# A change to a kernel

A Trainium2 kernel in Tile. Each change is traced through the code before it is run; then its result is given, and at the end why.

## The inputs

From the reference program:

~~~python
D_MODEL = 1024
BATCH = 1
SEQ = 1024
DEPTH = 1
GRID_W = 64
CTX_LEN = 256
EPS = 1e-6
DA_HEADS = 4
DA_D = 64
DA_DV = 2 * DA_D
ROPE_AXIS_DIM = DA_D // 2
ROPE_THETA = 10000.0
Q_BLOCK = 128
GDN_HEADS = 4
GDN_DK = 128
GDN_DV = 128
CONV_K = 3
CHUNK = 64
N_EXPERTS = 16
EXPERT_FF = 1024
CAP_FACTOR = 2
DA_QK = DA_HEADS * 2 * DA_D
DA_V = DA_HEADS * DA_DV
GDN_QK = GDN_HEADS * GDN_DK
GDN_V = GDN_HEADS * GDN_DV
GDN_QKV = 2 * GDN_QK + GDN_V
GDN_AB = 2 * 2 * GDN_HEADS
D_MIX = DA_V + GDN_V
IN_SPLIT_POINTS = (DA_QK, 2 * DA_QK, 2 * DA_QK + DA_V, 2 * DA_QK + DA_V + GDN_QKV, 2 * DA_QK + DA_V + GDN_QKV + GDN_V)
IN_COLS = 2 * DA_QK + DA_V + GDN_QKV + GDN_V + GDN_AB
SSM_WIDTH = D_MODEL // 2
SSM_GROUP = 16
SSM_GROUPS = SSM_WIDTH // SSM_GROUP
SSM_STATE = 64
N_HEADS = 8
HEAD_DIM = 64
ATTN_WIDTH = N_HEADS * HEAD_DIM
KV_DIM = HEAD_DIM
IDX_HEADS = 4
IDX_DIM = 64
INDEX_TOPK = 256
N_BRANCH = 2
D_FF = -(-8 * D_MODEL // (3 * 256)) * 256
RMS_EPS = 1e-6
DT_MIN = 1e-3
def setup_inputs(seed=0):
    out = dict(first_inputs(seed))
    for name, value in second_inputs(seed + 1).items():
        if name != "x":
            out[name + "_2"] = value
    return out
def setup_inputs(seed=0):
    import zlib
    import numpy as np
    out = dict(_drawn_inputs(seed))
    spreads = {}
    factors = {'b_mod': 3.756,
     'norm1_g': 3.579,
     'gdn_norm_g': 4.614,
     'lam_q1': 6.201,
     'lam_k1': 2.882,
     'lam_q2': 8.0,
     'lam_k2': 5.76,
     'da_subln_g': 4.333,
     'norm2_g': 4.183,
     'norm1_g_2': 5.786,
     'A_re_2': 64.0,
     'A_im_2': 33.184,
     'log_dt_2': 35.656,
     'B_re_2': 47.48,
     'B_im_2': 47.736,
     'C_re_2': 45.928,
     'C_im_2': 47.12,
     'b_glu_2': 48.995,
     'q_norm_g_2': 8.0,
     'k_norm_g_2': 8.0,
     'idx_k_norm_g_2': 8.0,
     'norm2_g_2': 3.576}
    for name, (base, spread) in spreads.items():
        noise = np.random.default_rng([zlib.crc32(name.encode()), seed]).standard_normal(out[name].shape)
        drawn = base * np.exp(spread * noise) if base else spread * noise
        out[name] = jnp.asarray(drawn.astype(out[name].dtype))
    for name, factor in factors.items():
        out[name] = (out[name] * factor).astype(out[name].dtype)
    return out
~~~

## The kernel

This version passes the check below. Parts that the changes do not touch are left out, as marked.

~~~python
import math
from contextlib import ExitStack
import numpy as np
import concourse.bass as bass
import concourse.tile as tile
from concourse import mybir
from concourse.masks import make_identity
F32 = mybir.dt.float32
F32R = mybir.dt.float32r
BF = mybir.dt.bfloat16
I32 = mybir.dt.int32
U32 = mybir.dt.uint32
# ... lines 13 to 15 left out
PSUM = bass.MemoryType.PSUM
DRAM = bass.MemoryType.DRAM
D = 1024
L = 1024
# ... lines 20 to 24 left out
class Ctx:
    def __init__(self, tc, I, out):
        self.tc, self.nc, self.I, self.out = tc, tc.nc, I, out
        self.pjb = None
        self.sub = self.nc.vector.tensor_sub
    def pool(self, es, name, bufs=1, space=None, side=None):
# ... lines 31 to 36 left out
    def mm(self, out, lhsT, rhs, start, stop):
        self.nc.tensor.matmul(out, lhsT, rhs, start=start, stop=stop, skip_group_check=True)
    def mm3(self, out, a, b, start, stop):
        self.mm(out, a[0], b[0], start, False)
        self.mm(out, a[0], b[1], False, False)
        self.mm(out, a[1], b[0], False, stop)
    def split(self, h, l, src):
        self.nc.scalar.activation(h, src, AF.Copy)
        self.nc.vector.tensor_sub(l, src, h.bitcast(F32))
    def wunit(self, src, kt, n):
        nc = self.nc
        raw = self.wraw.tile([128, kt, n], F32, name="wraw")
        nc.sync.dma_start(raw, src)
        h = self.wh.tile([128, kt, n], F32R, name="wh")
        l = self.wh.tile([128, kt, n], F32R, name="wl")
        nc.scalar.activation(h, raw, AF.Copy)
        self.sub(l, raw, h.bitcast(F32))
        return h, l
    def wblock(self, w, c0, n, per=4):
# ... lines 56 to 64 left out
    def rstd(self, pool, out, ss, n, width, scale, eps=EPS):
        t = pool.tile([128, n], F32, name="rstd_t")
        self.nc.vector.tensor_scalar(t, ss, scale, eps, op0=ALU.mult, op1=ALU.add)
        self.nc.gpsimd.tensor_tensor(out, t, self.mhalf[:, 0:1].to_broadcast([128, n]), op=ALU.pow)
def setup(K, cst):
    nc, I = K.nc, K.I
    K.ident = cst.tile([128, 128], F32, name="ident")
    make_identity(nc, K.ident)
    K.mhalf = cst.tile([128, 1], F32, name="mhalf")
    nc.vector.memset(K.mhalf, -0.5)
    K.ones = cst.tile([128, 128], F32, name="ones")
    nc.vector.memset(K.ones, 1.0)
    K.epsc = cst.tile([128, 1], F32, name="epsc")
    nc.vector.memset(K.epsc, EPS)
    K.iotap = cst.tile([128, 1], F32, name="iotap")
    nc.gpsimd.iota(K.iotap, pattern=[[0, 1]], base=0, channel_multiplier=1, allow_small_or_imprecise_dtypes=True)
    K.iota1 = cst.tile([128, 128], F32, name="iota1")
    nc.gpsimd.iota(K.iota1, pattern=[[1, 128]], base=1, channel_multiplier=0, allow_small_or_imprecise_dtypes=True)
    st = cst.tile([128, 128], F32, name="vecstage")
    nc.gpsimd.memset(st, 0.0)
    K.col = {}
# ... lines 86 to 90 left out
        K.col[name] = (r, n)
# ... lines 92 to 95 left out
        K.col[name] = (r, 8)
        r += 8
    K.nrows = r
# ... lines 99 to 101 left out
        K.col[name] = (r, 1)
        r += 1
    assert r <= 128
    K.vst = st
    K.vec = cst.tile([128, 128], F32, name="vec")
def vcol(K, name, i=0, n=1):
    r, _ = K.col[name]
    return K.vec[:, r + i:r + i + n]
def mod_set(K, s, ps, modsb, tag):
    nc = K.nc
    q = ps.tile([128, 512], F32, name="modps", tag=tag)
    for k in range(8):
        for h in range(2):
# ... lines 115 to 118 left out
            for i in range(2):
                j = 2 * h + i
                K.mm(q[32 * j:32 * j + 32, :], K.sct[:, k, :], w[:, i * 512:(i + 1) * 512], k == 0, k == 7)
    nc.scalar.activation(modsb, q, AF.Copy)
def stage_norm1(K, cst, hp):
    nc, I, tc = K.nc, K.I, K.tc
    K.hh = hp.tile([128, 8, NT], F32R, name="hh")
    K.hl = hp.tile([128, 8, NT], F32R, name="hl")
    with ExitStack() as s:
        wk = K.pool(s, "n1w", 2)
# ... lines 129 to 133 left out
        K.sct = cst.tile([128, 8, 32], F32, name="sct")
# ... lines 135 to 143 left out
        S = cst.tile([128, 2, 8], F32, name="modS")
        B = cst.tile([128, 2, 8], F32, name="modB")
        mv = mt.rearrange("p b (j r) -> p j b r", r=32)
        for c in range(2):
            nc.vector.tensor_add(md[:, c, :].rearrange("p (j b) -> p j b", b=4), mv[:, :, :, c],
                                 vcol(K, "b_mod", 0, 16).rearrange("p (j b) -> p j b", b=4))
            nc.vector.scalar_tensor_tensor(S[:, c, :], md[:, c, 8:16], 1.0, vcol(K, "norm1_g", 0, 8),
                                           op0=ALU.add, op1=ALU.mult)
            nc.vector.tensor_copy(B[:, c, :], md[:, c, 0:8])
        for c0, n in CHUNKS:
            xs = []
            for t in range(c0 // 128, (c0 + n) // 128):
# ... lines 156 to 164 left out
                xs.append(x)
            cc = 1 if c0 == 0 else 0
            for k in range(8):
# ... lines 168 to 171 left out
                nc.scalar.activation(ht[:, :n], tp[:, :n], AF.Identity, bias=B[:, cc, k:k + 1], scale=S[:, cc, k:k + 1])
# ... lines 173 to 181 left out
def proj_N(K, ps, w, t, n):
    q = ps.tile([128, 512], F32, name="pj", bufs=K.pjb)
    s = slice(t * 128, (t + 1) * 128)
# ... lines 185 to 187 left out
def bc4(ap):
    return ap.unsqueeze(2).to_broadcast([128, 4, 128])
def gdn_scalars(K, gs, wk, ps, w):
    nc, I = K.nc, K.I
# ... lines 192 to 204 left out
    nc.scalar.activation(e, e, AF.Exp, scale=-1.0)
# ... lines 206 to 210 left out
    K.g = g
    tp = K.ga.tile([128, 512], F32, name="ga")
# ... lines 213 to 215 left out
    K.tri = []
    for d in range(2):
# ... lines 218 to 222 left out
        K.tri.append(m)
    cp = K.ga.tile([128, 512], F32, name="ga")
    G = cp[:, 0:80].rearrange("p (t c) -> p t c", c=8)
    for d in range(2):
        K.mm(cp[:, 40 * d:40 * d + 40], K.tri[d], g[:, :, 4 * d:4 * d + 4], True, True)
    K.mm(cp[:, 80:160], K.ones, g[:, :, 0:8], True, True)
    G = gs.tile([128, 2, 10, 4], F32, name="G")
    GL = gs.tile([128, 2, 10, 4], F32, name="GL")
    nc.vector.tensor_copy(G, cp[:, 0:80].rearrange("p (d t c) -> p d t c", d=2, c=4))
    nc.vector.tensor_copy(GL, cp[:, 80:160].rearrange("p (t d c) -> p d t c", d=2, c=4))
    K.nG = gs.tile([128, 2, 10, 4], F32, name="nG")
    nc.vector.tensor_scalar(K.nG, G, -1.0, None, op0=ALU.mult)
    K.nGb = gs.tile([128, 2, 10, 4], F32, name="nGb")
    for d in range(2):
        nc.vector.tensor_add(K.nGb[:, d], K.nG[:, d], g[:, :, 8 + 4 * d:12 + 4 * d])
    K.rq = gs.tile([128, 8, 4], F32, name="rq")
    K.identr = gs.tile([128, 128], F32R, name="identr")
    nc.vector.tensor_copy(K.identr, K.ident)
    K.mask = []
    for d in range(2):
# ... lines 243 to 245 left out
        K.mask.append(m.rearrange("p h i -> p (h i)"))
    kds = gs.tile([128, 2, 10, 4], F32, name="kds")
    nc.vector.tensor_sub(kds, GL, G)
    nc.scalar.activation(kds, kds, AF.Exp)
    nc.scalar.activation(G, G, AF.Exp)
# ... lines 251 to 254 left out
    K.eG, K.glb, K.kds, K.beta = G, GL, kds, beta
def gdn_conv(K, wk, ps, w, blk, dst):
    nc = K.nc
    for h in range(4):
# ... lines 259 to 263 left out
        for c0, n in (LAT if blk == 0 else CHUNKS):
            q = proj_T(K, ps, w, h * 128, 128, c0, n)
            o = c0 + (1 if c0 < LC else 2)
            nc.scalar.activation(raw[:, o:o + n], q[:, :n], AF.Copy)
# ... lines 268 to 273 left out
        nc.scalar.activation(o, raw[:, s + 1:s + 1 + N], AF.Copy, scale=cw[1])
# ... lines 275 to 289 left out
def gdn_prep(K, wk, t):
    nc = K.nc
    s = slice(t * 128, (t + 1) * 128)
    lat = t >= 2
    kr = wk.tile([128, 4, 128], F32, name="kr", bufs=2)
    vt = wk.tile([128, 4, 128], F32, name="vt")
    nc.sync.dma_start(kr, K.kTd[:, :, s])
    nc.sync.dma_start(vt, K.vTd[:, :, s])
    tp = K.ga.tile([128, 4, 128], F32, name="ga")
    for h in range(4):
        nc.tensor.transpose(tp[:, h], kr[:, h], K.ident)
# ... lines 301 to 303 left out
    kn = wk.tile([128, 4, 128], F32, name="kn", bufs=2)
    nc.vector.tensor_mul(kn, tp, bc4(rk))
    nc.sync.dma_start(K.ktk[t], kn)
    tp = K.ga.tile([128, 4, 128], F32, name="ga")
    for h in range(4):
        nc.tensor.transpose(tp[:, h], kn[:, h], K.ident)
    kt = wk.tile([128, 4, 128], F32, name="kt", bufs=2)
    nc.scalar.activation(kt, tp, AF.Copy)
    tp = K.ga.tile([128, 4, 128], F32, name="ga")
    for h in range(4):
        nc.tensor.transpose(tp[:, h], vt[:, h], K.ident)
    vn = wk.tile([128, 4, 128], F32, name="vn")
    nc.scalar.activation(vn, tp, AF.Copy)
    nc.sync.dma_start(K.vtk[t], vn)
    kk = K.ga.tile([128, 4, 128], F32, name="ga")
    for h in range(4):
        K.mm(kk[:, h], kt[:, h], kt[:, h], True, True)
    kks = wk.tile([128, 4, 128], F32, name="kks", bufs=2)
    nc.scalar.activation(kks, kk, AF.Copy)
    if lat:
        qt = wk.tile([128, 4, 128], F32, name="qt", bufs=2)
        nc.sync.dma_start(qt, K.qTd[:, :, (t - 2) * 128:(t - 1) * 128])
        tp = K.ga.tile([128, 4, 128], F32, name="ga")
# ... lines 327 to 330 left out
        qk = K.ga.tile([128, 4, 128], F32, name="ga")
        for h in range(4):
            K.mm(qk[:, h], kt[:, h], qt[:, h], True, True)
        qks = wk.tile([128, 4, 128], F32, name="qks", bufs=2)
        nc.scalar.activation(qks, qk, AF.Copy)
    for d in range(2):
        gr = K.ga.tile([128, 4, 128], F32, name="ga")
        for h in range(4):
            K.mm(gr[:, h], K.g[:, t, 4 * d + h:4 * d + h + 1].to_broadcast([128, 128]), K.tri[d], h == 0, True)
        if lat:
            eg = wk.tile([128, 4, 128], F32, name="eg", bufs=2)
            nc.scalar.activation(eg, gr, AF.Exp)
            nc.gpsimd.tensor_mul(eg, eg, qt)
            nc.sync.dma_start(K.Qd[d, t - 2], eg)
        K.mm(gr.rearrange("p h i -> p (h i)"), K.identr, K.mask[d], False, True)
        e1 = wk.tile([128, 4, 128], F32, name="e1", bufs=2)
        if lat:
            for h in range(4):
                nc.scalar.activation(e1[:, h], gr[:, h], AF.Exp, bias=K.nG[:, d, t, h:h + 1])
            nc.vector.tensor_mul(e1, e1, qks)
            nc.sync.dma_start(K.Qk[d, t - 2], e1)
            e1 = wk.tile([128, 4, 128], F32, name="e1", bufs=2)
        for h in range(4):
            nc.scalar.activation(e1[:, h], gr[:, h], AF.Exp, bias=K.nGb[:, d, t, h:h + 1])
        nc.vector.tensor_mul(e1, e1, kks)
        nc.sync.dma_start(K.Ad[d, t].rearrange("h j i -> j h i"), e1)
def gdn_invert(K, wk, t0s, nt):
    nc = K.nc
    nu = nt * 4
    a = wk.tile([128, 32, 32], F32, name="ia")
    if nu < 16:
        nc.gpsimd.memset(a, 0.0)
    for d in range(2):
        for b in range(4):
            p0 = d * 64 + b * 16
            for i in range(nt):
                t = t0s[d] + i
                nc.sync.dma_start(a[p0 + i * 4:p0 + i * 4 + 4], K.Ad[d, t, :, b * 32:(b + 1) * 32, b * 32:(b + 1) * 32])
    m = wk.tile([128, 32, 32], F32, name="im")
    nc.vector.tensor_scalar(m[0:64], a[0:64], -1.0, None, op0=ALU.mult)
    nc.vector.tensor_scalar(m[64:128], a[64:128].rearrange("p j i -> p i j"), -1.0, None, op0=ALU.mult)
    x = wk.tile([128, 32, 32], F32, name="ix")
    nc.gpsimd.memset(x, 0.0)
    nc.gpsimd.memset(x.rearrange("p j i -> p (j i)")[:, 0:1024:33], 1.0)
    tmp = a
    for j in range(31, 0, -1):
        w = 32 - j
        nc.vector.tensor_mul(tmp[:, 0:j, 0:w], m[:, 0:j, j:j + 1].to_broadcast([128, j, w]),
                             x[:, j:j + 1, j:32].to_broadcast([128, j, w]))
        nc.vector.tensor_add(x[:, 0:j, j:32], x[:, 0:j, j:32], tmp[:, 0:j, 0:w])
    xt = m
    nc.vector.tensor_copy(xt, x.rearrange("p j i -> p i j"))
    for d in range(2):
        for b in range(4):
            p0 = d * 64 + b * 16
            for i in range(nt):
                t = t0s[d] + i
                sl = (d, t, slice(0, 4), slice(b * 32, (b + 1) * 32), slice(b * 32, (b + 1) * 32))
# ... lines 389 to 436 stand in the diff
    nc = K.nc
    lat = t >= 2
    last = (t == 9) if d == 0 else (t == 2)
    X = wk.tile([128, 4, 128], F32, name="sX", bufs=2)
    k = wk.tile([128, 4, 128], F32, name="sk", bufs=2)
    v = wk.tile([128, 4, 128], F32, name="sv", bufs=2)
    nc.sync.dma_start(X, K.Xm[d, t])
    nc.sync.dma_start(v, K.vtk[t])
    nc.sync.dma_start(k, K.ktk[t])
    if lat:
        qd = wk.tile([128, 4, 128], F32, name="sqd", bufs=2)
        aq = wk.tile([128, 4, 128], F32, name="saq", bufs=2)
        nc.sync.dma_start(qd, K.Qd[d, t - 2])
        nc.sync.dma_start(aq, K.Qk[d, t - 2])
    S = K.S[d]
    pu = K.ga.tile([128, 4, 128], F32, name="ga")
    if S is not None:
        wt = wk.tile([128, 4, 128], F32, name="swt", bufs=2)
        nc.sync.dma_start(wt, K.Wm[d, t])
    for h in range(4):
        K.mm(pu[:, h], X[:, h], v[:, h], h == 0, S is None)
    if S is not None:
        for h in range(4):
            K.mm(pu[:, h], wt[:, h], S[:, h], False, True)
    u = wk.tile([128, 4, 128], F32, name="u", bufs=2)
    nc.vector.tensor_mul(u, pu, bc4(K.beta[:, d, t, :]))
    if not last:
        kd = wk.tile([128, 4, 128], F32, name="kd")
        nc.gpsimd.tensor_mul(kd, k, bc4(K.kds[:, d, t, :]))
        pS = K.ga.tile([128, 4, 128], F32, name="ga")
        for h in range(4):
            K.mm(pS[:, h], kd[:, h], u[:, h], True, True)
        S2 = wk.tile([128, 4, 128], F32, name=f"S{d}")
        if S is None:
            nc.scalar.activation(S2, pS, AF.Copy)
        else:
            tS = wk.tile([128, 4, 128], F32, name="tS")
            nc.gpsimd.tensor_mul(tS, S, bc4(K.glb[:, d, t, :]))
            nc.vector.tensor_add(S2, tS, pS)
        K.S[d] = S2
    if lat:
        po = K.ga.tile([128, 4, 128], F32, name="ga")
        for h in range(4):
            K.mm(po[:, h], qd[:, h], S[:, h], h == 0, False)
        for h in range(4):
            K.mm(po[:, h], aq[:, h], u[:, h], False, True)
        if first:
            o = wk.tile([128, 4, 128], F32, name="ogs")
            nc.scalar.activation(o, po, AF.Copy)
# ... lines 486 to 488 left out
def gdn_out(K, wk, t, po):
# ... lines 490 to 501 left out
    nc.gpsimd.tensor_mul(sg, sg, bc4(q[:, 2]))
    nc.vector.tensor_mul(sg, sg, o)
    tp = K.ga.tile([128, 4, 128], F32, name="ga")
# ... lines 505 to 507 left out
    nc.scalar.activation(y, tp, AF.Copy)
    nc.sync.dma_start(K.yTd[:, 4:8, t * 128:(t + 1) * 128], y)
SHUF = [(i + 16) % 32 for i in range(32)]
def da_proj_qk(K, wk, ps, w, h, dst, ctx):
    nc = K.nc
    b = 0 if ctx else LC
    for c0, n in (CHUNKS if ctx else LAT):
        q = proj_T(K, ps, w, h * 128, 128, c0, n)
        r = wk.tile([128, 512], F32, name="ra")
        nc.scalar.activation(r[:, :n], q[:, :n], AF.Copy)
# ... lines 518 to 525 left out
def da_lambda(K, wk, ps):
    nc, I = K.nc, K.I
# ... lines 528 to 533 left out
    nc.vector.reduce_sum(s, pr, axis=AX.X)
# ... lines 535 to 539 left out
    K.mm(p[:, 0:1], K.ones[0:1, :], r, True, True)
    nc.vector.tensor_copy(K.nlam, p[:, 0:1])
def da_load(K, hd, wk, h):
# ... lines 543 to 549 left out
    lo, hi = slice(0, 64), slice(64, 128)
    Q, KS = [], []
    kl = hd.tile([128, NT], F32R, name="da_kl")
    for i, (a, b) in enumerate(((lo, hi), (hi, lo))):
        qs = hd.tile([128, L], F32R, name=f"da_qs{i}")
        nc.scalar.activation(qs[a], q[a], AF.Copy, scale=-0.125)
        nc.vector.scalar_tensor_tensor(qs[b], q[a], -0.125, qs[a].bitcast(F32), op0=ALU.mult, op1=ALU.subtract)
        ks = hd.tile([128, NT], F32R, name=f"da_ks{i}")
        nc.scalar.activation(ks[a], k[a], AF.Copy)
        nc.scalar.activation(ks[b], k[a], AF.Copy)
        nc.vector.tensor_sub(kl[a], k[a], ks[a].bitcast(F32))
        Q.append(qs)
        KS.append(ks)
    return Q, KS, kl, v
def da_unit(K, wk, ps, hd, qb, o):
    nc = K.nc
    Q, KS, kl, v = hd
    qs = slice(qb * 128, (qb + 1) * 128)
# ... lines 568 to 572 left out
    for i in range(2):
        half = slice(0, 64) if i == 0 else slice(64, 128)
        e = wk.tile([128, NT], F32, name=f"E{i}")
        for j, (c0, n) in enumerate(cs):
            p = ps.tile([128, 512], F32, name="sc", bufs=3)
            K.mm(p[:, :n], Q[i][:, qs], KS[i][:, c0:c0 + n], True, False)
            K.mm(p[:, :n], Q[i][half, qs], kl[half, c0:c0 + n], False, True)
            nc.vector.tensor_reduce(mn[:, i, j:j + 1], p[:, :n], axis=AX.X, op=ALU.min)
            nc.scalar.activation(e[:, c0:c0 + n], p[:, :n], AF.Exp, bias=mn[:, i, j:j + 1], scale=-1.0,
                                 accum_out=ls[:, i, j:j + 1])
        E.append(e)
    nc.vector.tensor_reduce(t[:, 0], mn, axis=AX.X, op=ALU.min)
    for i in range(2):
        nc.scalar.activation(sc[:, i], mn[:, i], AF.Exp, scale=-1.0, bias=t[:, 0, i:i + 1])
    nc.vector.tensor_mul(l2, ls, sc)
    nc.vector.reduce_sum(t[:, 1], l2, axis=AX.X)
# ... lines 589 to 595 left out
    at = wk.tile([128, 10, 128], F32, name="at")
    for k0 in range(0, 10, 4):
# ... lines 598 to 601 left out
        nc.scalar.activation(at[:, k0:k0 + n], tp[:, :n], AF.Copy)
    po = ps.tile([128, 128], F32, name="po", bufs=1)
    for k in range(10):
        K.mm(po, at[:, k], v[:, k], k == 0, k == 9)
# ... lines 606 to 620 left out
    return K.wblock(w, c0, 512, per=2)
# ... lines 622 to 631 left out
def v_proj(K, wk, ps, w):
    nc = K.nc
    for t in range(10):
        q = proj_N(K, ps, w, t, 512)
        o = wk.tile([128, 512], F32, name="ra")
        nc.scalar.activation(o, q, AF.Copy)
        nc.sync.dma_start(K.vd[t * 128:(t + 1) * 128, :], o)
def stage_mixer(K, cst, dr, rows):
    nc, I, tc = K.nc, K.I, K.tc
    K.kTd = dr.tile([128, 4, NT], F32, name="kTd")
    K.vTd = dr.tile([128, 4, NT], F32, name="vTd")
    K.qTd = dr.tile([128, 4, L], F32, name="qTd")
    K.ktk = dr.tile([10, 128, 4, 128], F32, name="ktk")
    K.vtk = dr.tile([10, 128, 4, 128], F32, name="vtk")
    K.Ad = dr.tile([2, 10, 4, 128, 128], F32, name="Ad")
    K.Xd = dr.tile([2, 10, 4, 128, 128], F32, name="Xd")
    K.Td = dr.tile([2, 10, 4, 128, 128], F32, name="Td")
    K.Xm = dr.tile([2, 10, 128, 4, 128], F32, name="Xm")
    K.Wm = dr.tile([2, 10, 128, 4, 128], F32, name="Wm")
    K.Qd = dr.tile([2, 8, 128, 4, 128], F32, name="Qd")
    K.Qk = dr.tile([2, 8, 128, 4, 128], F32, name="Qk")
    K.qrd = dr.tile([4, 128, L], F32, name="qrd")
    K.krd = dr.tile([4, 128, NT], F32, name="krd")
    K.vd = dr.tile([NT, 512], F32, name="vd")
    K.sgd = dr.tile([8, 128, 4, 128], F32, name="sgd")
    K.ogd = dr.tile([8, 128, 4, 128], F32, name="ogd")
    K.yTd = dr.tile([128, 8, L], F32, name="yTd")
    K.nlam = cst.tile([128, 1], F32, name="nlam")
    K.dagr = cst.tile([128, 128], F32, name="dagr")
    nc.sync.dma_start(K.dagr, I["da_subln_g"].to_broadcast([128, 128]))
    nc.vector.tensor_scalar(K.dagr, K.dagr, 0.8, None, op0=ALU.mult)
    with ExitStack() as s0:
        gs = K.pool(s0, "gs", 1)
        sp = s0.enter_context(ExitStack())
        K.ga = K.pool(sp, "gap", GAB, PSUM)
        sr = s0.enter_context(ExitStack())
        with ExitStack() as s1:
            K.wraw = K.pool(s1, "wraw", 2)
            K.wh = K.pool(s1, "wh", 5)
            hp = K.pool(s1, "hp", 1)
            stage_norm1(K, cst, hp)
            ps = K.pool(s1, "pjp", 8 - GAB, PSUM)
            win = I["w_in"][0]
            with ExitStack() as s2:
                wk = K.pool(s2, "cvw", 2)
                da_lambda(K, wk, ps)
                gdn_scalars(K, gs, wk, ps, K.wblock(win, 3584, 16))
                gdn_conv(K, wk, ps, wcols(K, win, 2048), 1, K.kTd)
                s5_prep(K, cst, dr, K.pool(s2, "s5w", 1), K.ga)
                gdn_conv(K, wk, ps, wcols(K, win, 1536), 0, K.qTd)
                gdn_conv(K, wk, ps, wcols(K, win, 2560), 2, K.vTd)
                zt = wk.tile([128, 512], F32, name="zt", bufs=1)
                nc.gpsimd.memset(zt, 0.0)
                for dst in (K.Xd, K.Td):
                    for d in range(2):
                        nc.sync.dma_start(
                            dst[d].rearrange("t h j i -> (t h j i)").rearrange("(a p f) -> p a f", p=128, f=512),
                            zt.unsqueeze(1).to_broadcast([128, 10, 512]))
            wk = K.pool(sr, "gw", 1, side="right")
            for ts in ((0, 1), (2, 3, 4, 5), (6, 7, 8, 9)):
                for t in ts:
# ... lines 693 to 704 stand in the diff
            nc.sync.dma_start(K.cos, I["rope_cos"])
            nc.sync.dma_start(K.sin, I["rope_sin"])
            w = wcols(K, win, 0)
            for h in range(4):
                da_proj_qk(K, wk, ps, w, h, K.qrd, False)
            w = wcols(K, win, 512)
            for h in range(4):
                da_proj_qk(K, wk, ps, w, h, K.krd, True)
            v_proj(K, wk, ps, wcols(K, win, 1024))
            gate_proj(K, wk, ps, wcols(K, win, 3072))
        with ExitStack() as s1:
            wk = K.pool(s1, "sw", 1)
            K.S = [None, None]
            o0 = list(range(10))
            o1 = [1, 0] + list(range(9, 1, -1))
            seen = set()
            for s in range(10):
                for d, t in ((0, o0[s]), (1, o1[s])):
                    gdn_step(K, wk, t, d, t not in seen)
                    seen.add(t)
            sr.close()
            rp = K.pool(rows, "rows", 1, side="right")
            ap = K.pool(s0, "macc", 2, side="right")
            ps = K.pool(s1, "dap", 1, PSUM)
            hdp = K.pool(s1, "hd", 1)
            wk = K.pool(s1, "daw", 2)
            for h in range(4):
                hd = da_load(K, hdp, wk, h)
                for g in range(2):
                    o = wk.tile([128, 4, 128], F32, name="o_sb")
                    for j in range(4):
                        da_unit(K, wk, ps, hd, 4 * g + j, o[:, j])
                    da_out(K, wk, ps, h, g, o)
            mod_rows(K, rp, ap, K.ga)
def mod_rows(K, rp, ap, ps):
    nc, I = K.nc, K.I
    acc = ap.tile([128, 4096], F32, name="macc", bufs=1)
    for k in range(8):
        for h in range(2):
            w = ap.tile([128, 2048], F32, name="mw")
            c0 = 2048 * (h + 1)
            nc.sync.dma_start(w, I["w_mod"][0, k * 128:(k + 1) * 128, c0:c0 + 2048])
# ... lines 747 to 753 left out
    for i in range(4):
        r = rp.tile([128, 1024], F32, name=f"modrow{i}")
        for c in range(2):
            q = ps.tile([128, 512], F32, name="ga")
            K.mm(q, K.ones, acc[:, i * 1024 + c * 512:i * 1024 + (c + 1) * 512], True, True)
# ... lines 759 to 761 left out
        rows.append(r)
    K.gt1, K.sh2, K.g2, K.gt2 = rows
    for c in range(2):
        s = slice(c * 512, (c + 1) * 512)
# ... lines 766 to 768 left out
def stage_wout(K, bp, dr):
    nc, I = K.nc, K.I
    K.xacc = dr.tile([L, D], F32, name="xacc")
    K.h2d = dr.tile([L, D], F32, name="h2d")
    K.affT = bp.tile([16, L], F32, name="affT")
    K.aux = bp.tile([128, 8, 16, 5], BF, name="aux")
    with ExitStack() as s:
        ps = K.pool(s, "wop", 2, PSUM)
        wk = K.pool(s, "wow", 2)
# ... lines 778 to 780 left out
        for t in range(8):
            ts = slice(t * 128, (t + 1) * 128)
# ... lines 783 to 785 left out
            nc.scalar.activation(yh, y, AF.Copy)
# ... lines 787 to 791 left out
            for c in range(2):
                cs = slice(c * 512, (c + 1) * 512)
# ... lines 794 to 806 left out
            for k0 in (0, 4):
# ... lines 808 to 810 left out
                nc.scalar.activation(hT[:, k0:k0 + 4], tp, AF.Copy)
            lg = ps.tile([128, 512], F32, name="lg")
            for k in range(8):
                K.mm(lg[:16, 0:128], wr[:, k, :], hT[:, k], k == 0, k == 7)
            lt = wk.tile([16, 128], F32, name="lt")
            nc.scalar.activation(lt, lg[:16, 0:128], AF.Copy)
# ... lines 817 to 819 left out
            nc.vector.reduce_max(sm[:, 0:1], lp[:, 0:16], axis=AX.X)
# ... lines 821 to 846 left out
    one = wk.tile([16, L], F32, name="one16", tag="hid")
    nc.gpsimd.memset(one, 1.0)
    nc.vector.tensor_tensor_scan(wa, one, sel, 0.0, op0=ALU.mult, op1=ALU.add)
    nc.vector.tensor_mul(wa, wa, sel)
    K.slot = bp.tile([128, 8, 16], F32, name="slot")
# ... lines 852 to 856 left out
def stage_moe(K, bp):
    nc, I = K.nc, K.I
    with ExitStack() as s:
        K.wraw = K.pool(s, "mraw", 6)
        K.wh = K.pool(s, "mwh", 4)
        wk = K.pool(s, "mow", 2)
# ... lines 863 to 866 left out
        def pick(e):
# ... lines 868 to 871 left out
            for t in range(8):
                K.mm(p[:, 0:5], oh[:, t], K.aux[:, t, e, :], t == 0, t == 7)
# ... lines 874 to 878 left out
            g = wk.tile([128, 1], F32, name="eg", bufs=4)
# ... lines 880 to 887 left out
        def matmul(w, e, xh, xl, tag):
            q = [ps.tile([128, 512], F32, name=tag, bufs=2) for _ in range(2)]
            for k0 in range(0, 8, 2):
                h, l = unit(w, e, k0)
                for c in range(2):
                    cs = slice(c * 512, (c + 1) * 512)
# ... lines 894 to 907 left out
        for e in range(16):
# ... lines 909 to 911 left out
            pg = matmul(I["w_gate"], e, xh, xl, "pg")
            hid = wk.tile([128, D], F32, name="hid")
            for c in range(2):
                nc.scalar.activation(hid[:, c * 512:(c + 1) * 512], pg[c], AF.Silu)
            pu = matmul(I["w_up"], e, xh, xl, "pu")
            for c in range(2):
                cs = slice(c * 512, (c + 1) * 512)
                nc.vector.tensor_mul(hid[:, cs], hid[:, cs], pu[c])
            hh, hl = transposed(hid, "h")
            py = matmul(I["w_down"], e, hh, hl, "pg")
            ye = wk.tile([128, D], F32, name="ye", bufs=1)
            for c in range(2):
                cs = slice(c * 512, (c + 1) * 512)
                nc.vector.scalar_tensor_tensor(ye[:, cs], py[c], gate[e], K.gt2[:, cs], op0=ALU.mult, op1=ALU.mult)
# ... lines 926 to 928 left out
def s5_prep(K, cst, dr, wk, ps):
    nc, I = K.nc, K.I
    V, P = nc.vector, nc.gpsimd
    K.s5i = dr.tile([32, 128, 128], F32, name="s5i")
    K.s5o = dr.tile([32, 128, 128], F32, name="s5o")
    K.s5p = dr.tile([32, 64, 256], F32, name="s5p")
    K.s5k = dr.tile([32, 16, 240], F32, name="s5k")
    K.rho = cst.tile([128, 32], F32, name="rho")
    def T(name, n=1):
        return wk.tile([128, 32], F32, name="s5" + name) if n == 1 else wk.tile([128, n, 32], F32, name="s5" + name)
# ... lines 939 to 942 left out
    ldt = T("dt")
    nc.sync.dma_start(ldt, I["log_dt_2"].to_broadcast([128, 32]))
    t1 = T("t1")
# ... lines 946 to 950 left out
    def expm1(name, z, one):
        k, r, o, p2 = T("ek"), T("er"), T(name), wk.tile([128, 32], I32, name="s5ei")
# ... lines 953 to 963 left out
    A = T("A", 2)
    tp = ps.tile([128, 4, 128], F32, name="ga")
# ... lines 966 to 969 left out
    z, x = T("z"), T("x")
    V.tensor_mul(z, ar, dt)
    V.tensor_mul(x, ai, dt)
    den = T("den")
# ... lines 974 to 977 left out
    n = T("n")
# ... lines 979 to 982 left out
    y, y2, s, cm = T("y"), T("y2"), T("s"), T("cm")
# ... lines 984 to 994 left out
    pr, pi = T("pr", 9), T("pi", 9)
    V.memset(pr[:, 0], 1.0)
    V.memset(pi[:, 0], 0.0)
    mag, co = T("mag"), T("co")
# ... lines 999 to 1002 left out
    u, v = T("u", 4), T("v", 4)
    for k in (1, 2, 4):
        a, b, o = slice(1, 1 + k), slice(k, k + 1), slice(k + 1, 2 * k + 1)
        B = [q[:, b].to_broadcast([128, k, 32]) for q in (pr, pi)]
        V.tensor_mul(u[:, :k], pr[:, a], B[0])
        P.tensor_mul(v[:, :k], pi[:, a], B[1])
        V.tensor_sub(pr[:, o], u[:, :k], v[:, :k])
        u, v = T("u", 4), T("v", 4)
        V.tensor_mul(u[:, :k], pr[:, a], B[1])
        P.tensor_mul(v[:, :k], pi[:, a], B[0])
        V.tensor_add(pi[:, o], u[:, :k], v[:, :k])
        u, v = T("u", 4), T("v", 4)
# ... lines 1015 to 1017 left out
    nr, cr, ci = T("nr"), T("cr"), T("ci")
# ... lines 1019 to 1041 left out
    for nm, m in (("b", 16), ("a", 8)):
        tc_, ts_ = T("c" + nm, m), T("s" + nm, m)
# ... lines 1044 to 1046 left out
        while k < m:
            V.tensor_scalar(co, cm, 1.0, None, op0=ALU.add)
            C = co.unsqueeze(1).to_broadcast([128, k, 32])
            S = s.unsqueeze(1).to_broadcast([128, k, 32])
# ... lines 1051 to 1053 left out
            P.tensor_mul(v[:, :k], ts_[:, :k], S)
# ... lines 1055 to 1058 left out
            P.tensor_mul(v[:, :k], tc_[:, :k], S)
# ... lines 1060 to 1063 left out
        tabs.append((tc_, ts_))
    (cb, sb), (ca, sa) = tabs
    lo, hi = slice(0, 64), slice(64, 128)
# ... lines 1067 to 1071 left out
    V.tensor_scalar(bv[lo, 1], bv[lo, 1], -1.0, None, op0=ALU.mult)
# ... lines 1073 to 1091 left out
    for i in range(2):
        tp = ps.tile([128, 4, 128], F32, name="ga")
        for a in range(4):
            nc.tensor.transpose(tp[:, a], cs[:, a, i], K.ident)
        nc.scalar.activation(cv[:, i].rearrange("p g q -> p (g q)"), tp.rearrange("p a x -> p (a x)"), AF.Copy)
    V.tensor_scalar(cv[hi, 0], cv[hi, 0], -1.0, None, op0=ALU.mult)
# ... lines 1098 to 1107 left out
    G = 4
    for q0 in range(0, 32, G):
        gs = slice(q0, q0 + G)
        def outer(E, name, n, m, a, b, c, d, op, h=128):
            sh = [h, G, n, m]
# ... lines 1113 to 1117 left out
        def ga(t, n0, n, h=128):
            return t[:h, n0:n0 + n, gs].rearrange("p t g -> p g t")
        e3, e2 = (lambda t: t.unsqueeze(3)), (lambda t: t.unsqueeze(2))
        f = outer(V, "s5f", 8, 16, e3(ga(pr, 0, 8)), e2(bb[:, gs]), e3(ga(pi, 0, 8)), e2(jb[:, gs]), ALU.add)
        co_ = outer(V, "s5c", 9, 16, e3(ga(pr, 0, 9)), e2(cv[:, 0, gs]), e3(ga(pi, 0, 9)), e2(cv[:, 1, gs]), ALU.subtract)
        A_, B_ = [ga(t, 0, 8, 64) for t in (ca, sa)], [ga(t, 0, 16, 64) for t in (cb, sb)]
# ... lines 1124 to 1128 left out
        wi = wk.tile([128, G, 128], F32, name="s5wi")
        tp = ps.tile([128, 4, 128], F32, name="ga")
        for g in range(G):
            nc.tensor.transpose(tp[:, g], f[:, g].rearrange("p t q -> p (t q)"), K.ident)
        nc.scalar.activation(wi, tp, AF.Copy)
        nc.sync.dma_start(K.s5i[gs].rearrange("g p x -> p g x"), wi)
        nc.sync.dma_start(K.s5o[gs].rearrange("g p x -> p g x"), co_[:, :, 1:9].rearrange("p g t q -> p g (t q)"))
        kp = ps.tile([128, 4, 128], F32, name="ga")
        for g in range(G):
            K.mm(kp[32 * g:32 * g + 32, 0], bb[:, q0 + g:q0 + g + 2].rearrange("p g q -> p (g q)"),
                 co_[:, g, 0:8].rearrange("p t q -> p (t q)"), True, True)
        ks = wk.tile([128, 128], F32, name="s5ks")
        nc.scalar.activation(ks, kp[:, 0], AF.Copy)
        V.scalar_tensor_tensor(ks[:, 0:16], dl, dc[:, q0 // 4:q0 // 4 + 1], ks[:, 0:16], op0=ALU.mult, op1=ALU.add)
        for g in range(G):
            nc.sync.dma_start(K.s5k[q0 + g, :, 112:240], ks[32 * g:32 * g + 16])
def s5_main(K, wk, ps, uTd, yd):
# ... lines 1146 to 1150 left out
    lo, hi = slice(0, 64), slice(64, 128)
    T = [128, 4, 128]
    for h in range(2):
        y = wk.tile([128, 16, 128], F32, name="s5y")
        for b in range(4):
            g0 = 16 * h + 4 * b
            gs = slice(g0, g0 + 4)
            wi, wo, u, m = (wk.tile(T, F32, name="s5" + n) for n in ("wi", "wo", "u", "m"))
# ... lines 1159 to 1163 left out
            for p in (lo, hi):
# ... lines 1165 to 1167 left out
            e = ps.tile(T, F32, name="s5e")
            yp = ps.tile(T, F32, name="s5yp")
            for g in range(4):
                K.mm(e[:, g], wi[:, g], u[:, g], g == 0, True)
            for g in range(4):
                K.mm(yp[:, g], m[:, g], u[:, g], g == 0, False)
            a, r, z, c = (wk.tile(T, F32, name="s5" + n) for n in "arzc")
            V.tensor_mul(a, e, co)
            V.tensor_mul(r[lo], e[hi], si[hi])
            V.scalar_tensor_tensor(r[hi], e[lo], -1.0, si[lo], op0=ALU.mult, op1=ALU.mult)
# ... lines 1178 to 1182 left out
            V.scalar_tensor_tensor(r[lo], z[hi], -1.0, si[hi], op0=ALU.mult, op1=ALU.mult)
            V.tensor_mul(r[hi], z[lo], si[lo])
# ... lines 1185 to 1187 left out
            for g in range(4):
                K.mm(yp[:, g], wo[:, g], s[:, g, 0:128], False, True)
# ... lines 1190 to 1194 left out
def stage_norm2(K, hp, dr):
    nc, I = K.nc, K.I
    K.hh = hp.tile([128, 8, L], F32R, name="hh")
    K.hl = hp.tile([128, 8, L], F32R, name="hl")
    K.x1d = dr.tile([L, D], F32, name="x1d")
    with ExitStack() as s:
        wk = K.pool(s, "n2w", 2)
# ... lines 1202 to 1205 left out
        for c0 in (0, 512):
            xs = []
            for t in range(c0 // 128, c0 // 128 + 4):
# ... lines 1209 to 1220 left out
                xs.append(x)
            for k in range(8):
# ... lines 1223 to 1227 left out
                nc.scalar.activation(o, tp, AF.Copy, scale=g)
# ... lines 1229 to 1232 left out
LO, HI = slice(0, 64), slice(64, 128)
def stack(K, dst, src):
    for par, (a, b) in enumerate(((LO, HI), (HI, LO))):
        K.nc.scalar.activation(dst[a, par], src[a], AF.Copy)
        K.nc.vector.tensor_sub(dst[b, par], src[a], dst[a, par].bitcast(F32))
def idx_tile(K, wk, ps, w, t):
    nc = K.nc
    ts = slice(t * 128, (t + 1) * 128)
    q = proj_N(K, ps, w, t, 452)
    raw = wk.tile([128, 452], F32, name="xr")
    nc.scalar.activation(raw, q[:, 0:452], AF.Copy)
    nc.scalar.activation(K.V[:, t, 0:64], raw[:, 64:128], AF.Copy)
# ... lines 1245 to 1260 left out
    for i, (nm, H, Lw) in enumerate((("k_norm_g_2", K.kh, K.kl), ("idx_k_norm_g_2", K.ih, K.il))):
        g = vcol(K, nm)
        nc.scalar.activation(H[:, ts], tp[:, i], AF.Copy, scale=g)
# ... lines 1264 to 1269 left out
    acc = K.X[t]
# ... lines 1271 to 1282 left out
def scores(K, lg, q, half, kh, kl, n):
    n2 = 0 if n <= 512 else max(256, n - 512)
    o = 512 - (n - n2) if n2 else 0
    for c0, m in ((0, n - n2), (n - n2, n2)):
        if m:
            c, k = slice(o + c0, o + c0 + m), slice(c0, c0 + m)
            K.mm(lg[:, c], q, kh[:, k], True, False)
            K.mm(lg[:, c], q[half], kl[half, k], False, True)
    return lg[:, o:o + n]
def q_tile(K, wk, ps, w, t):
# ... lines 1293 to 1297 left out
    nc.vector.reduce_sum(ss[:, 0], sq, axis=AX.X)
# ... lines 1299 to 1304 left out
    nc.scalar.activation(qt, tp, AF.Copy, scale=vcol(K, "q_norm_g_2"))
    nc.sync.dma_start(K.qsd[t], qt)
class Chain:
    def __init__(self, K, wk, b, by_sign):
        self.K, self.wk, self.b, self.by_sign = K, wk, b, by_sign
        self.n, self.x = (b + 1) * 128, K.X[b]
# ... lines 1311 to 1313 left out
        return self.wk.tile([128, 1], dt, name="b" + name + ("a" if self.by_sign else "v"))
# ... lines 1315 to 1317 left out
    def step(self, k):
        V = self.K.nc.vector
        cnt, cand = self.t("n"), self.cand.bitcast(F32)
        if self.by_sign:
            jk = self.wk.tile([128, 1024], BF, name="bja", bufs=1)
            self.K.nc.scalar.activation(jk[:, :self.n], self.x, AF.Sign, bias=cand, scale=-1.0, accum_out=cnt)
# ... lines 1324 to 1344 left out
    def finish(self):
        V = self.K.nc.vector
        if self.by_sign:
# ... lines 1348 to 1350 left out
            u, lo, hi = self.t("u", U32), self.t("l", U32), self.t("h", U32)
            V.tensor_tensor(u, self.cand, self.neg, op=ALU.bitwise_xor)
            V.tensor_scalar(lo, u, 0xFFFF, None, op0=ALU.bitwise_and)
            V.tensor_scalar(hi, u, 16, None, op0=ALU.logical_shift_right)
            lf, hf, cy = self.t("lf"), self.t("hf"), self.t("cy")
            V.tensor_add(lf, lo, up)
            V.tensor_scalar(cy, lf, 65536.0, None, op0=ALU.is_ge)
            V.tensor_add(hf, hi, cy)
            V.scalar_tensor_tensor(lf, cy, -65536.0, lf, op0=ALU.mult, op1=ALU.add)
            lo, hi = self.t("l", U32), self.t("h", U32)
            V.tensor_copy(lo, lf)
            V.tensor_copy(hi, hf)
            V.tensor_scalar(hi, hi, 16, None, op0=ALU.logical_shift_left)
            u, c = self.t("u", U32), self.t("c", U32)
            V.tensor_tensor(u, hi, lo, op=ALU.bitwise_or)
            V.tensor_tensor(c, u, self.neg, op=ALU.bitwise_xor)
            self.cand = c
        T = self.cand.bitcast(F32)
        gt, need = self.t("g"), self.t("w")
        self.count_gt(T, gt)
        V.tensor_scalar(need, gt, -1.0, 256.0, op0=ALU.mult, op1=ALU.add)
        return T, need
# ... lines 1373 to 1378 left out
def select(K, wk, blocks):
# ... lines 1380 to 1384 left out
    for ch in chains:
        T, need = ch.finish()
        n, x = ch.n, ch.x
        e = wk.tile([128, 1024], BF, name="se", bufs=1)
        V.tensor_scalar(e[:, :n], x, T, None, op0=ALU.is_equal)
# ... lines 1390 to 1392 left out
        V.scalar_tensor_tensor(e[:, :n], x, T, e[:, :n], op0=ALU.is_gt, op1=ALU.add)
        V.tensor_scalar(K.M[ch.b], e[:, :n], -NEG, NEG, op0=ALU.mult, op1=ALU.add)
def attend(K, wk, ps, b):
# ... lines 1396 to 1401 left out
    for hp in range(2):
        po = ps.tile([128, 2, 2, 128], F32, name="po", bufs=1)
        for pp in range(2):
            p = 2 * hp + pp
            st = wk.tile([128, 8], F32, name="ast")
            S = []
            for par in range(2):
# ... lines 1409 to 1411 left out
                nc.vector.tensor_tensor_reduce(out=s[:, :n], in0=lg, in1=K.M[b], scale=1.0, scalar=MASKED,
                                               op0=ALU.add, op1=ALU.max, accum_out=st[:, par:par + 1])
                nc.vector.tensor_scalar(st[:, 2 + par:3 + par], st[:, par:par + 1], -0.125, None, op0=ALU.mult)
                nc.scalar.activation(s[:, :n], s[:, :n], AF.Exp, scale=0.125, bias=st[:, 2 + par:3 + par],
# ... lines 1416 to 1418 left out
                S.append(s)
            for k0 in range(0, b + 1, 2):
                kn = min(2, b + 1 - k0)
                tp = ps.tile([128, 2, 2, 128], F32, name="tp")
                for k in range(kn):
                    for par in range(2):
                        nc.tensor.transpose(tp[:, k, par], S[par][:, (k0 + k) * 128:(k0 + k + 1) * 128], K.ident)
                h = wk.tile([128, 2, 2, 128], F32R, name="aph", bufs=3)
                l = wk.tile([128, 2, 2, 128], F32R, name="apl", bufs=3)
                K.split(h[:, :kn], l[:, :kn], tp[:, :kn])
                for k in range(kn):
                    kt = k0 + k
                    K.mm(po[:, pp], K.V[:, kt], h[:, k], kt == 0 and pp == 0, False)
                    K.mm(po[LO, pp], K.V[:, kt, 0:64], l[:, k], False, kt == b)
        lw = wk.tile([64, 2, 2, 128], F32, name="aol")
        nc.scalar.activation(lw, po[HI], AF.Copy)
# ... lines 1435 to 1438 left out
def u_tile(K, wk, ps, f):
# ... lines 1440 to 1442 left out
    for c in range(2):
        q = proj_T(K, ps, w, 0, 128, c * 512, 512)
        nc.scalar.activation(o[:, :, c * 64:c * 64 + 64], q.rearrange("p (c t) -> p t c", t=8), AF.Copy)
    nc.sync.dma_start(K.uTd[f * 128:(f + 1) * 128], o)
def gate_tile(K, wk, ps, f):
# ... lines 1448 to 1450 left out
    for c in range(2):
        q = proj_T(K, ps, w, 0, 128, c * 512, 512)
        nc.scalar.activation(o[:, c * 512:(c + 1) * 512], q, AF.Copy)
    nc.sync.dma_start(K.sgt[f], o)
def stage_attn(K, dr):
    nc = K.nc
    K.qsd = dr.tile([8, 128, 4, 128], F32, name="qsd")
    K.uTd = dr.tile([512, 8, 128], F32, name="uTd")
    K.sgt = dr.tile([16, 128, L], F32, name="sgt")
    K.yatd = dr.tile([128, 4, L], F32, name="yatd")
    with ExitStack() as s:
        hp = K.pool(s, "h2p", 1)
        kp = K.pool(s, "kvp", 1)
        K.kh = kp.tile([128, L], F32R, name="kh")
        K.kl = kp.tile([128, L], F32R, name="kl")
        K.V = kp.tile([128, 8, 128], F32R, name="V")
        mk = kp.tile([128, 36 * 128], BF, name="madd")
        x = kp.tile([128, 33 * 128], F32, name="isc")
        K.ones_row = kp.tile([128, L], BF, name="onesr")
        nc.gpsimd.memset(K.ones_row, 1.0)
        o = lambda b: b * (b + 1) // 2 * 128
        K.M = [mk[:, o(b):o(b + 1)] for b in range(8)]
        K.X = [None, None] + [x[:, o(b) - 384:o(b + 1) - 384] for b in range(2, 8)]
# ... lines 1474 to 1489 left out
        K.wraw = K.pool(s, "w3r", 2)
        K.wh = K.pool(s, "w3h", 2)
        ps = K.pool(s, "b3p", 2, PSUM)
        K.pjb = 1
        fk = K.pool(s, "fil", 2)
        wk = K.pool(s, "atw", 2)
# ... lines 1496 to 1508 left out
    K.pjb = None
# ... lines 1510 to 1513 left out
def branch(K, wk, ps, w, y, gate, first, put):
    nc = K.nc
    for f0 in range(0, 8, 2):
        hs, ls = K.wblock(w, f0 * 128, 256)
        for f in range(f0, f0 + 2):
# ... lines 1519 to 1525 left out
            for c in range(2):
                cs, m = slice(c * 512, (c + 1) * 512), slice((f - f0) * 128, (f - f0 + 1) * 128)
# ... lines 1528 to 1536 left out
def glu(K, wk, ps, yd, yh, yl):
    nc, I = K.nc, K.I
    wh, wl = K.wblock(I["w_glu_2"][0], 0, 512, per=2)
    src = yd.rearrange("(k p) t c -> p k (t c)", p=128)
    for c in range(2):
        cs = slice(c * 512, (c + 1) * 512)
# ... lines 1543 to 1548 left out
        for f in range(4):
            q = ps.tile([128, 512], F32, name="pj", bufs=2)
            m = slice(f * 128, (f + 1) * 128)
# ... lines 1552 to 1558 left out
            nc.scalar.activation(oh, sv, AF.Copy)
            nc.vector.tensor_sub(ol, sv, oh.bitcast(F32))
def stage_merge(K, big, dr):
    nc, I = K.nc, K.I
    yd = dr.tile([512, 8, 128], F32, name="ysd")
    mad = dr.tile([8, 128, L], F32, name="mad")
    with ExitStack() as s:
        K.wraw = K.pool(s, "w4r", 2)
        K.wh = K.pool(s, "w4h", 4)
        wk = K.pool(s, "mgw", 2)
# ... lines 1569 to 1580 left out
        A = big.tile([128, 8, L], F32R, name="A")
        B = big.tile([128, 8, L], F32R, name="B")
        branch(K, wk, ps, I["w_proj_ssm_2"][0], (yh, yl), 0, mad, (A, B))
    return A, B
def stage_out2(K, A, B, dr):
    nc, I = K.nc, K.I
    K.x2d = dr.tile([L, D], F32, name="x2d")
    with ExitStack() as s:
        K.wraw = K.pool(s, "w5r", 2)
        K.wh = K.pool(s, "w5h", 8)
        wk = K.pool(s, "o2w", 2)
# ... lines 1592 to 1595 left out
        for t in range(8):
            ts = slice(t * 128, (t + 1) * 128)
# ... lines 1598 to 1600 left out
            for c in range(2):
                cs = slice(c * 512, (c + 1) * 512)
                q = ps.tile([128, 512], F32, name="pj", bufs=4)
                for k in range(8):
                    K.mm3(q, (A[:, k, ts], B[:, k, ts]), (w[c][0][k], w[c][1][k]), k == 0, k == 7)
# ... lines 1606 to 1611 left out
            for k0 in (0, 4):
# ... lines 1613 to 1615 left out
                K.split(A[:, k0:k0 + 4, ts], B[:, k0:k0 + 4, ts], tp)
FF = 22
def stage_ffn(K, big, A, B, out):
    nc, I = K.nc, K.I
    with ExitStack() as s:
        hp = K.pool(s, "hidp", 1)
        K.wraw = K.pool(s, "w6r", 2)
        K.wh = K.pool(s, "w6h", 3)
        wk = K.pool(s, "ffw", 2)
# ... lines 1625 to 1627 left out
        for f in range(FF):
            g, u = (K.wblock(w, f * 128, 128, per=8) for w in (wg, wu))
            for c in range(2):
                cs = slice(c * 512, (c + 1) * 512)
                P = []
                for wh, wl in (g, u):
                    q = ps.tile([128, 512], F32, name="pj")
                    for k in range(8):
                        K.mm3(q, (wh[k], wl[k]), (A[:, k, cs], B[:, k, cs]), k == 0, k == 7)
                    P.append(q)
# ... lines 1638 to 1641 left out
        l = big.tile([128, 8, L], F32R, name="B")
        wdv = wd.rearrange("(k p) n -> p k n", p=128)
        for c in range(2):
            cs = slice(c * 512, (c + 1) * 512)
            Q = [ps.tile([128, 512], F32, name="pj") for _ in range(8)]
            for k in range(FF):
# ... lines 1648 to 1651 left out
                for t in range(8):
                    ts = slice(t * 128, (t + 1) * 128)
                    K.mm3(Q[t], (h[:, i, ts], l[:, i, ts]), (wh[:, k % 2], wl[:, k % 2]), k == 0, k == FF - 1)
            for t in range(8):
                ts = slice(t * 128, (t + 1) * 128)
# ... lines 1657 to 1661 left out
def block2_tail(K, dr, out):
    with ExitStack() as s:
        big = K.pool(s, "big", 1)
        A, B = stage_merge(K, big, dr)
        stage_out2(K, A, B, dr)
        stage_ffn(K, big, A, B, out)
def run_all(tc, I, out):
    K = Ctx(tc, I, out)
# ... lines 1670 to 1700 left out
def kernel(**inputs):
# ... lines 1702 to 1714 left out
    for i, (shape, dtype) in enumerate(_OUTS):
        dt = _mybir.dt.from_np(_np.dtype(dtype))
        outs.append(nc.dram_tensor(f"out_{i}_dram", shape, dt, kind="ExternalOutput").ap())
# ... lines 1718 to 1721 left out
~~~

## The check

Each version is built for the chip and then run in the instruction-level simulator with its race detector on. The run must end, and the outputs must be finite and agree with the reference within bounds. A version can fail by a data race, a semaphore race, a deadlock, NaN or inf, wrong values, a read of memory that it has not written, or a refusal by the build. The simulator fills memory that was never written with NaN and refuses most reads of bytes that still belong to an earlier tile. Tile gives a tile its slot at its first write; tiles of one tag take their slots in the order in which the code first writes them, while other ready work may be reordered; a deadlock over slots is found when the kernel is built.

## Change 1, to the kernel above

~~~diff
--- before.py
+++ after.py
@@ -389,48 +389,58 @@
                 pp = slice(p0 + i * 4, p0 + i * 4 + 4)
                 nc.sync.dma_start(K.Xd[sl], (x if d == 0 else xt)[pp])
                 nc.sync.dma_start(K.Td[sl], (xt if d == 0 else x)[pp])
-def gdn_merge(K, wk, t, d):
+def gdn_merge(K, wk, t):
     nc = K.nc
     def new(name, tag, n=128, bufs=2):
         return wk.tile([128, 4, n], F32, name=name, tag=tag, bufs=bufs)
-    B, X, T = new("mB", "kr"), new("mX", "kn"), new("mT", "kt")
-    for o, s in ((B, K.Ad), (X, K.Xd), (T, K.Td)):
-        nc.sync.dma_start(o, s[d, t].rearrange("h j i -> j h i"))
+    def bank():
+        return K.ga.tile([128, 4, 128], F32, name="ga")
+    B, X, T = ([new(n + "0", a), new(n + "1", a)] for n, a in (("mB", "kr"), ("mX", "kn"), ("mT", "kt")))
+    for d in range(2):
+        for o, s in ((B, K.Ad), (X, K.Xd), (T, K.Td)):
+            nc.sync.dma_start(o[d], s[d, t].rearrange("h j i -> j h i"))
     G = new("mG", "kks", 64)
-    pg = K.ga.tile([128, 4, 128], F32, name="ga")
-    px = K.ga.tile([128, 4, 128], F32, name="ga")
+    pg, px, py = bank(), bank(), bank()
     pairs = []
-    for b in range(2):
-        lo, hi = slice(b * 64, b * 64 + 32), slice(b * 64 + 32, b * 64 + 64)
-        pairs.append((lo, hi) if d == 0 else (hi, lo))
-    for F, S in pairs:
+    for d in range(2):
+        for b in range(2):
+            lo, hi = slice(b * 64, b * 64 + 32), slice(b * 64 + 32, b * 64 + 64)
+            pairs.append((d, lo, hi) if d == 0 else (d, hi, lo))
+    for d, F, S in pairs:
         for h in range(4):
-            K.mm(pg[S, h, 0:32], B[F, h, S], T[F, h, F], True, True)
-        nc.scalar.activation(G[S, :, 0:32], pg[S, :, 0:32], AF.Copy, scale=-1.0)
-    for F, S in pairs:
+            K.mm(pg[S, h, 0:32], B[d][F, h, S], T[d][F, h, F], True, True)
+    nc.scalar.activation(G[:, :, 0:32], pg[:, :, 0:32], AF.Copy, scale=-1.0)
+    for d, F, S in pairs:
         for h in range(4):
-            K.mm(px[F, h, 0:32], G[S, h, 0:32], X[S, h, S], True, True)
-            K.mm(px[S, h, 0:32], X[S, h, S], G[S, h, 0:32], True, True)
-        nc.scalar.activation(X[F, :, S], px[F, :, 0:32], AF.Copy)
-        nc.vector.tensor_copy(T[S, :, F], px[S, :, 0:32])
+            K.mm(px[F, h, 0:32], G[S, h, 0:32], X[d][S, h, S], True, True)
+            K.mm(py[S, h, 0:32], X[d][S, h, S], G[S, h, 0:32], True, True)
+    for d, F, S in pairs:
+        nc.scalar.activation(X[d][F, :, S], px[F, :, 0:32], AF.Copy)
+        nc.vector.tensor_copy(T[d][S, :, F], py[S, :, 0:32])
+    pg, px = bank(), bank()
     lo, hi = slice(0, 64), slice(64, 128)
-    F, S = (lo, hi) if d == 0 else (hi, lo)
-    pg = K.ga.tile([128, 4, 128], F32, name="ga")
-    px = K.ga.tile([128, 4, 128], F32, name="ga")
-    for h in range(4):
-        K.mm(pg[S, h, 0:64], B[F, h, S], T[F, h, F], True, True)
-    nc.scalar.activation(G[S], pg[S, :, 0:64], AF.Copy, scale=-1.0)
-    for h in range(4):
-        K.mm(px[F, h, 0:64], G[S, h, :], X[S, h, S], True, True)
-    nc.vector.tensor_copy(X[F, :, S], px[F, :, 0:64])
-    nc.sync.dma_start(K.Xm[d, t], X)
-    if t != d:
-        k, bk, wt = new("mk", "vt", bufs=1), new("bk", "qks"), new("wt", "eg")
-        nc.sync.dma_start(k, K.ktk[t])
-        nc.vector.tensor_mul(bk, k, bc4(K.eG[:, d, t, :]))
-        pw = K.ga.tile([128, 4, 128], F32, name="ga")
+    pairs = [(0, lo, hi), (1, hi, lo)]
+    for d, F, S in pairs:
         for h in range(4):
-            K.mm(pw[:, h], bk[:, h], X[:, h], True, True)
+            K.mm(pg[S, h, 0:64], B[d][F, h, S], T[d][F, h, F], True, True)
+    G = new("mG2", "kks", 64)
+    nc.scalar.activation(G, pg[:, :, 0:64], AF.Copy, scale=-1.0)
+    for d, F, S in pairs:
+        for h in range(4):
+            K.mm(px[F, h, 0:64], G[S, h, :], X[d][S, h, S], True, True)
+    for d, F, S in pairs:
+        nc.vector.tensor_copy(X[d][F, :, S], px[F, :, 0:64])
+        nc.sync.dma_start(K.Xm[d, t], X[d])
+    k = new("mk", "vt", bufs=1)
+    nc.sync.dma_start(k, K.ktk[t])
+    for d in range(2):
+        if t == d:
+            continue
+        bk, wt = new("bk", "qks"), new("wt", "eg")
+        nc.gpsimd.tensor_mul(bk, k, bc4(K.eG[:, d, t, :]))
+        pw = bank()
+        for h in range(4):
+            K.mm(pw[:, h], bk[:, h], X[d][:, h], True, True)
         nc.scalar.activation(wt, pw, AF.Copy, scale=-1.0)
         nc.sync.dma_start(K.Wm[d, t], wt)
 def gdn_step(K, wk, t, d, first):
@@ -693,12 +703,10 @@
                     gdn_prep(K, wk, t)
                 if ts[0] == 6:
                     for t in range(6):
-                        for d in range(2):
-                            gdn_merge(K, wk, t, d)
+                        gdn_merge(K, wk, t)
                 gdn_invert(K, wk, (ts[0], ts[0]), len(ts))
-            for t in range(6, 10):
-                for d in range(2):
-                    gdn_merge(K, wk, (t, 15 - t)[d], d)
+            for t in (9, 8, 7, 6):
+                gdn_merge(K, wk, t)
             wk = K.pool(s1, "dpw", 2)
             K.cos = wk.tile([128, L], F32, name="cos", bufs=1)
             K.sin = wk.tile([128, L], F32, name="sin", bufs=1)
~~~

### Trace

1. The diff, hunk by hunk.
- Hunk 1, head: `gdn_merge` loses `d`. `B`, `X`, `T` become two tiles each on tags `kr`, `kn`, `kt` (`bufs=2`), loaded from `K.Ad`, `K.Xd`, `K.Td`.
- Hunk 1, 32-block level: three `ga` PSUM tiles `pg, px, py` instead of two. Four pairs share them. One full-partition copy into `G`. The second product goes to `py`.
- Hunk 1, 64-block level: new `pg, px`, a second `kks` tile `mG2`, both directions in each bank.
- Hunk 1, tail: `k` (tag `vt`, `bufs=1`) is loaded once, `bk` moves from `nc.vector` to `nc.gpsimd`, and `t == d` is skipped.
- Hunk 2: one call per `t`; the last merges run as 9, 8, 7, 6.

2. The pairs at the 32-block level, with Qn for partitions 32n to 32n+31:
- d=0, b=0: F=Q0, S=Q1
- d=0, b=1: F=Q2, S=Q3
- d=1, b=0: F=Q1, S=Q0
- d=1, b=1: F=Q3, S=Q2

Each `ga` tile is 4 × 128 × 4 = 2048 bytes per partition, one bank. Head h writes columns 128h to 128h+31.

3. Does the wide copy `G[:, :, 0:32] <- pg[:, :, 0:32]` read unwritten PSUM? `pg[S, h, 0:32]` is written for S = Q1, Q3, Q0, Q2, which is all 128 partitions for every h. The later reads `G[S, h, 0:32]` stay in columns 0:32. At the 64 level, `pg[S, h, 0:64]` covers hi (d=0) and lo (d=1), and `mG2` is written whole before `G[S, h, :]` is read. Nothing unwritten is read.

4. Do the directions overwrite each other? `px[F]` takes Q0, Q2, Q1, Q3 and `py[S]` takes Q1, Q3, Q0, Q2, each quadrant once. Every matmul has `True, True`, so no accumulation group is open when written-bits are cleared, and clearing bits leaves the data. The copies write `X[d][F, :, S]` and `T[d][S, :, F]` after all matmuls, which read only the diagonal blocks `X[d][S, h, S]`. The arithmetic per direction equals the old function.

5. Row tiles into one bank. The Trainium skill, "TensorE: Matmul & The Clock Gate", states that the row tile follows the start partition of `lhsT`/`rhs`, the column tile follows the output's start partition, and matmuls in distinct row groups run concurrently. Tile gives two TensorE instructions queue order only, and that order does not suffice for writes from different row tiles into one bank.

Old code, d=0:
- `pg`: pair 0 runs row tile 0 into bank `pg`. The `activation` reading `pg[S]` stands inside the loop. Tile serializes same-bank pairs of two engines within a tensor, so pair 1 (row tile 64) waits on that read, which waits on pair 0's completion.
- `px`: both matmuls of a pair read `G[S]` and `X[S]`, the same row tile. The two copies stand before the next pair.
- 64 level: one row tile per bank.

So every change of row tile on a bank was separated by an engine read.

6. New code, first call, t=0. The loop issues 16 matmuls into `pg` with nothing between them:
- matmuls 0 to 3: operands `B[0][Q0]`, `T[0][Q0]`, row tile 0
- matmuls 4 to 7: row tile 64
- matmuls 8 to 11: `B[1][Q1]`, row tile 32
- matmuls 12 to 15: row tile 96

The `activation` has moved out of the loop, and its waits went with it. Between matmul 3 (row tile 0) and matmul 4 (row tile 64) only queue order remains. The Trainium skill, "PSUM — Partial Sum Buffer", quotes the vendor guide: different column tiles may use one bank together, but different row tiles may not access the same bank at the same time, and software must synchronize them.

The same page measured the collision for one bank × quadrant. Here the four outputs lie in different quadrants (Q1, Q3, Q0, Q2), which is the one doubt. The vendor rule and Tile's exception are both stated per bank, and the printed lines hold no wait that closes the gap.

The pattern repeats in `px` and `py` (row tiles 32, 96, 0, 64) and at the 64 level in `pg` (rows 0, then 64) and `px` (rows 64, then 0). It recurs in the calls for t=5 and for t=6, the last. This is an unordered PSUM bank access on every call.

7. PSUM slots. The line setting `GAB` is left out. First writes come in the order `pg`, `px`, `py`. `pg` is released after the copy into `G`. `px` and `py` are written alternately and are live together, so two slots are needed. With two slots: `pg` in A, `px` in B, `py` waits for A, freed by a ScalarE copy that depends only on the `pg` matmuls. The 64-level `pg` takes a slot freed by the copies, which wait on nothing later. `pw` follows the release of the second `pg`. No cycle appears for two or more slots.

8. SBUF tags. `kr`, `kn`, `kt` now hold two live tiles in two slots. The earlier holders are `gdn_prep` tiles or the previous merge, whose readers come earlier in the code and need nothing from this call. The previous merge's `pw` needs `k`, `bk`, `wt` on other tags. `mG` and `mG2` fill the two `kks` slots, and `mG` is released after the `px`/`py` matmuls. `k` on `vt` is released after both `bk` products. At t=0 only d=1 reads it, at t=1 only d=0, so it always has a reader. Tile sizes are unchanged, so no space is added.

9. `nc.gpsimd.tensor_mul(bk, k, bc4(K.eG[...]))`: `bk` and `k` are SBUF tiles, and `K.eG` is the `gs` tile `G`, also SBUF. The engine's PSUM ban is not touched. Its neighbours on GpSimd write other tiles, and the reader `pw` on TensorE gets its wait from Tile.

10. DRAM order. Merges 0 to 5 follow inverts of (0, 1) and (2..5), unchanged. Merges 9, 8, 7, 6 follow `gdn_invert` for 6..9, which writes both directions. `K.Xm[d, t]` is written for all 20 pairs. `K.Wm` is skipped for (0, 0) and (1, 1), the two steps where `gdn_step` has `S is None` (`o0[0] = 0`, `o1[0] = 1`). Every read has its writer.

11. Weighing. Values, coverage, slots and DRAM order all close. The remaining fault is step 6: back-to-back matmuls from different row tiles into one bank, first in `pg` at t=0, after the removal of the interleaved copies that ordered them. It is structural and present on every schedule. The disjoint output quadrants leave room for a pass. The forecast is a PSUM bank conflict reported as a data race.

Verdict before the run: it fails with a data race (chance of passing: 40 in 100).

### Result

The version passed the check.

## Why change 1 passed

A near version failed with a data race:

~~~text
PsumBankConflict: PSUM bank conflict (core 0): PE WRITE(ga_3842) and the earlier PE WRITE(ga_3842) both use PSUM bank 0, partitions 32-63, and nothing orders them: the earlier instruction is PE instruction #2073 and engine PE is only synchronized with PE instructions through #2062. PSUM collision: two Tensor Engine matmuls from different row tiles (stationary operands at SBUF partitions 32 and 0, tiling mode 32x32) write the same PSUM bank quadrant (partitions 32-63 and 32-63) without ordering. The PE array runs different row tiles of one tiling mode concurrently; on trn2 this is NRT error 1004 (PSUM_COLLISION) at 4 or more fp32 columns per matmul and silently wrong sums at 1-2 columns.
[cut]
~~~

From that version to this one:

~~~diff
--- before.py
+++ after.py
@@ -401,5 +401,5 @@
             nc.sync.dma_start(o[d], s[d, t].rearrange("h j i -> j h i"))
     G = new("mG", "kks", 64)
-    pg, px = bank(), bank()
+    pg, px, py = bank(), bank(), bank()
     pairs = []
     for d in range(2):
@@ -414,8 +414,8 @@
         for h in range(4):
             K.mm(px[F, h, 0:32], G[S, h, 0:32], X[d][S, h, S], True, True)
-            K.mm(px[S, h, 32:64], X[d][S, h, S], G[S, h, 0:32], True, True)
+            K.mm(py[S, h, 0:32], X[d][S, h, S], G[S, h, 0:32], True, True)
     for d, F, S in pairs:
         nc.scalar.activation(X[d][F, :, S], px[F, :, 0:32], AF.Copy)
-        nc.vector.tensor_copy(T[d][S, :, F], px[S, :, 32:64])
+        nc.vector.tensor_copy(T[d][S, :, F], py[S, :, 0:32])
     pg, px = bank(), bank()
     lo, hi = slice(0, 64), slice(64, 128)
~~~

The risk is the run of back-to-back matmuls from four row tiles into shared `ga` banks, with the copies moved out of the loops. The message sets the deciding rule: two row tiles of one tiling mode conflict when they write the same bank quadrant unordered.

With Qn for partitions 32n to 32n+31, each quadrant of each bank has a single writing row tile:
- `pg`: Q1, Q3, Q0, Q2 from rows 0, 64, 32, 96
- `px`: Q0, Q2, Q1, Q3 from rows 32, 96, 0, 64
- `py`: Q1, Q3, Q0, Q2 from rows 32, 96, 0, 64

`pg, px, py = bank(), bank(), bank()` keeps this true. The near version wrote `px[S, h, 32:64]`. There the pair d=0, b=0 wrote Q1 from row 32 and the pair d=1, b=0 wrote `px[F, h, 0:32]` in Q1 from row 0, the only two writers of `px` that fit the message (partitions 32-63, operands at 32 and 0). Disjoint columns did not help. The old function also put both products in `px`, but with one direction per call each quadrant had one row tile.

The Trainium skill, "PSUM — Partial Sum Buffer", measured this collision per bank × quadrant, while the vendor sentence it quotes speaks of the whole bank, wider than the message. Different row tiles in different quadrants of one bank on a chip: not run.

The trace in hindsight. Step 6 went wrong. It noted that "the four outputs lie in different quadrants (Q1, Q3, Q0, Q2), which is the one doubt", then concluded "This is an unordered PSUM bank access on every call." It assumed the per-bank wording decides, although the collision the same page measured is per bank × quadrant. Step 11 repeated this as "structural and present on every schedule".

Step 4 already held the answer: "each quadrant once". Pairing those quadrants with the row tiles of step 6 gives one row tile per quadrant in `pg`, `px` and `py`, and one per half at the 64 level. The added bank `py` was read only as a guard against overwriting, not as the line that keeps rows 32 and 0 out of one quadrant.

Step 5 had already taken the per-bank wording as its premise ("that order does not suffice for writes from different row tiles into one bank"). Its reading of the old copies as separating the row tiles is true, but that code did not depend on them for this rule: its pairs also wrote disjoint quadrants. The slot, tag and DRAM steps stand, and no second fault was named.

To carry over. When a change packs matmuls from several row tiles into one PSUM bank, tabulate for each bank × quadrant the operand start partitions of its writers. Two row tiles of one tiling mode in one quadrant without a wait or an explicit drain conflict even on disjoint columns; one row tile per quadrant passed this check.
